# A change to a kernel

A Trainium2 kernel in Tile. Each change is traced through the code before it is run; then its result is given, and at the end why.

## The inputs

From the reference program:

~~~python
D_MODEL = 2048
BATCH = 1
SEQ = 256
DEPTH = 1
DA_HEADS = 8
DA_HEAD_DIM = 64
DA_V_DIM = 2 * DA_HEAD_DIM
NSA_HEADS = 16
NSA_KV_GROUPS = 4
NSA_HEADS_PER_GROUP = NSA_HEADS // NSA_KV_GROUPS
NSA_HEAD_DIM = 64
CMP_BLOCK = 32
CMP_STRIDE = 16
CMP_HIDDEN = 256
SLC_BLOCK = 64
SLC_TOPK = 16
N_LOCAL_BLOCKS = 2
WINDOW = 512
Q_BLOCK = 128
REL_BUCKETS = 32
REL_MAX_DIST = 128
REL_HEADS = DA_HEADS + NSA_HEADS
PEER_HEADS = 8
PEER_NKEYS = 128
PEER_EXPERTS = PEER_NKEYS * PEER_NKEYS
PEER_KEY_DIM = 128
PEER_TOPK = 16
PEER_CHUNK = 128
DN_ALPHA = (2 * DEPTH) ** 0.25
DN_BETA = (8 * DEPTH) ** -0.25
LN_EPS = 1e-5
NEG = -1e30
FORCE_SCORE = 1e4
DA_QK_W = DA_HEADS * 2 * DA_HEAD_DIM
DA_V_W = DA_HEADS * DA_V_DIM
NSA_Q_W = NSA_HEADS * NSA_HEAD_DIM
NSA_KV_W = NSA_KV_GROUPS * NSA_HEAD_DIM
NSA_GATE_W = 3 * NSA_HEADS
IN_SIZES = (DA_QK_W, DA_QK_W, DA_V_W, NSA_Q_W, NSA_KV_W, NSA_KV_W, NSA_KV_W, NSA_KV_W, NSA_KV_W, NSA_KV_W, NSA_GATE_W, D_MODEL, D_MODEL)
~~~

The reference program's inputs, by name, type and shape:

~~~text
x: float32 [1, 256, 2048]
w_in: float32 [1, 2048, 9776]
da_lam_q: float32 [1, 2, 64]
da_lam_k: float32 [1, 2, 64]
da_subln_g: float32 [1, 128]
cmp_pe_k: float32 [1, 32, 64]
cmp_w1_k: float32 [1, 2048, 256]
cmp_w2_k: float32 [1, 256, 64]
cmp_pe_v: float32 [1, 32, 64]
cmp_w1_v: float32 [1, 2048, 256]
cmp_w2_v: float32 [1, 256, 64]
w_branch_da: float32 [1, 1024, 2048]
w_branch_nsa: float32 [1, 1024, 2048]
w_out: float32 [1, 2048, 2048]
ln1_g: float32 [1, 2048]
ln1_b: float32 [1, 2048]
peer_wq: float32 [1, 2048, 1024]
peer_subkey1: float32 [1, 128, 64]
peer_subkey2: float32 [1, 128, 64]
peer_u: float32 [1, 16384, 2048]
peer_v: float32 [1, 16384, 2048]
ln2_g: float32 [1, 2048]
ln2_b: float32 [1, 2048]
rel_bias: float32 [32, 24]
~~~

## The kernel

This version passes the check below. Parts that the changes do not touch are left out, as marked.

~~~python
import math
from contextlib import ExitStack
import numpy as np
import concourse.bass as bass
import concourse.tile as tile
from concourse import mybir
from concourse._compat import with_exitstack
F32 = mybir.dt.float32
F32R = mybir.dt.float32r
F16 = mybir.dt.float16
U32 = mybir.dt.uint32
I32 = mybir.dt.int32
AF = mybir.ActivationFunctionType
OP = mybir.AluOpType
AX = mybir.AxisListType
PSUM = bass.MemoryType.PSUM
DRAM = bass.MemoryType.DRAM
S = 256
D = 2048
KT = 16
HALF = 1024
ALPHA = 2.0 ** 0.25
EPS = 1e-5
BIG = 3.0e38
NEG = -1e30
NCB = 15
NCAND = 50
I2 = 128
GSCALE = 2.0 ** 14
GCOST = 1.2
WARM = 12
CHUNKS = (
    ("qd0", "T", 512), ("qd1", "T", 512), ("kd0", "T", 512), ("kd1", "T", 512),
    ("vd0", "N", 512), ("vd1", "N", 512), ("cc", "T", 512), ("kk", "T", 512),
# ... lines 35 to 38 left out
CAND_SEGS = ((0, 1, 16), (1, 1, 8), (2, 1, 5), (3, 1, 4), (4, 1, 3), (5, 3, 2), (8, 8, 1))
def dap(t, offset, ap):
    return bass.AP(tensor=t.tensor, offset=t.offset + offset, ap=ap)
class Stream:
    def __init__(self, nc, pool, nraw, nsplit):
        self.nc = nc
        self.pool = pool
        self.nraw = nraw
        self.nsplit = nsplit
        self.jobs = []
        self.raw = {}
        self.parts = {}
        self.loaded = 0
        self.split_to = 0
        self.pos = 0
        self.cap = None
        self.depth = 2
    def add(self, src, width, kind="split", dest=None):
        self.jobs.append((src, width, kind, dest))
    def load_to(self, n):
        while self.loaded < min(n, len(self.jobs)):
            src, width, _, _ = self.jobs[self.loaded]
            t = self.pool.tile([128, HALF], F32, name="raw", bufs=self.nraw)
            self.nc.sync.dma_start(t[:, :width], src)
            self.raw[self.loaded] = t
            self.loaded += 1
    def split_upto(self, n, sub=None):
        sub = sub or self.nc.vector
        while self.split_to < min(n, len(self.jobs), self.cap or n):
            i = self.split_to
            self.load_to(i + 1)
            _, width, kind, dest = self.jobs[i]
            raw = self.raw.pop(i)
            if kind == "split":
                his, los = [], []
                nb = 1 if width <= 512 else 2
                w = width // nb
                for b in range(nb):
                    hi = self.pool.tile([128, 512], F32R, name="hi", bufs=self.nsplit)
                    lo = self.pool.tile([128, 512], F32R, name="lo", bufs=self.nsplit)
                    r = raw[:, b * w:b * w + w]
                    self.nc.scalar.copy(hi[:, :w], r)
                    sub.tensor_tensor(lo[:, :w], r, hi[:, :w].bitcast(F32), op=OP.subtract)
                    his.append(hi[:, :w])
                    los.append(lo[:, :w])
                self.parts[i] = (his, los)
            elif kind == "dest":
                hv, lv = dest()
                self.nc.scalar.copy(hv, raw[:, :width])
                sub.tensor_tensor(lv, raw[:, :width], hv.bitcast(F32), op=OP.subtract)
                self.parts[i] = None
            else:
                self.parts[i] = (raw,)
            self.split_to += 1
    def take(self):
        i = self.pos
        self.pos += 1
        self.split_upto(i + 1)
        return self.parts.pop(i)
    def ahead(self):
        self.split_upto(self.pos + self.depth)
        self.load_to(self.split_to + self.nraw)
@with_exitstack
def block_kernel(ctx, tc, x, xT, w_in, rel_bias, onehot, lamq, lamk, subln_g, pe, w1, w2k, w2v, cmask,
                 wbda, wbnsa, wout, ln1_gT, ln1_bT, ln1_g, ln1_b, wq, subk, u, v, ln2_g, ln2_b, out):
    nc = tc.nc
    V, A, PE, GP = nc.vector, nc.scalar, nc.tensor, nc.gpsimd
    ctx.enter_context(tc.manual_schedule())
    const = ctx.enter_context(tc.tile_pool(name="const", bufs=1))
    stream = ctx.enter_context(tc.tile_pool(name="stream", bufs=3))
    dram = ctx.enter_context(tc.tile_pool(name="dram", bufs=1, space=DRAM))
    psctx = ExitStack()
    ps = psctx.enter_context(tc.tile_pool(name="ps", bufs=1, space=PSUM))
    W = Stream(nc, stream, 3, 6)
    deferred = []
    late = []
    slots = []
    state = {"c": 0.0}
    def flush(every=False):
        for q in (deferred, late) if every else (deferred,):
            for f in q:
                f()
            q.clear()
    def step(fn, credit=1.0):
        part = W.take()
        flush()
        now, late[:] = list(late), []
        state["c"] = min(state["c"] + credit, 2.0)
        post = None
        while credit and slots and state["c"] > 0 and post is None:
            cost, pre, post = slots.pop(0)
            state["c"] -= cost
            if pre:
                pre()
        for f in now:
            f()
        W.ahead()
        fn(*(part or ()))
        if post:
            post()
    def drain():
        flush(True)
        while slots:
            _, pre, post = slots.pop(0)
            if pre:
                pre()
            if post:
                post()
            flush()
    def bg(cost, pre, post=None):
        slots.append((cost, pre, post))
    def bank(name, bufs):
        return ps.tile([128, 512], F32, name=name, bufs=bufs)
    def mm(o, a, b, start, stop):
        PE.matmul(o, a, b, start=start, stop=stop, skip_group_check=True)
    def mm_T(bk, his, los, mh, ml, k0, klast):
        for a, (h, l) in enumerate(zip(his, los)):
            k = k0 + a
            for cb in range(4):
                o = bk[cb // 2][:, 256 * (cb % 2):256 * (cb % 2) + 256]
                cs = slice(128 * cb, 128 * cb + 128)
                mm(o, h[:, cs], mh[:, k, :], k == 0 and cb % 2 == 0, False)
                mm(o, h[:, cs], ml[:, k, :], False, False)
                mm(o, l[:, cs], mh[:, k, :], False, k == klast)
    def mm_N(bk, his, los, sh, sl, k0, tiles, kfirst=0, klast=15):
        for a, (h, l) in enumerate(zip(his, los)):
            k = k0 + a
            for t in tiles:
                ts = slice(128 * t, 128 * t + 128)
                mm(bk[t], sh[:, k, ts], h, k == kfirst, False)
                mm(bk[t], sh[:, k, ts], l, False, False)
                mm(bk[t], sl[:, k, ts], h, False, k == klast)
    def halves(pair):
        return [[t[:, 0:512], t[:, 512:1024]] for t in pair]
    def identity(pool):
        t = pool.tile([128, 128], F32, name="ident")
        GP.memset(t, 0.0)
        GP.affine_select(out=t, in_=t, compare_op=OP.not_equal, fill=1.0, base=0,
                         pattern=[[-1, 128]], channel_multiplier=1)
        return t
    eps = const.tile([128, 1], F32, name="eps")
    V.memset(eps, EPS)
    bias_d = dram.tile([24, 383], F32, name="bias_d")
    skew_d = dram.tile([24, 128, 383], F32, name="skew_d")
    h_d = dram.tile([128, 2, D], F32, name="h_d")
    act_d = dram.tile([I2 // 2, 128, 512], F32, name="act_d")
    pL = ExitStack()
    lp = pL.enter_context(tc.tile_pool(name="lp", bufs=1))
    ident = identity(lp)
    warm = bank("tp", 1)
    for _ in range(WARM):
        mm(warm[:, 0:128], ident, ident, True, True)
    pX = ExitStack()
    xp = pX.enter_context(tc.tile_pool(name="xp", bufs=1))
    pA = ExitStack()
    xhi = xp.tile([128, KT, S], F32R, name="xhi")
    xlo = xp.tile([128, KT, S], F32R, name="xlo")
    def x_job(k, n):
        W.add(dap(xT, k * S, [[KT * S, 128], [1, n * S]]), n * S, "dest",
              lambda: [t[:, k:k + n, :].rearrange("p a b -> p (a b)") for t in (xhi, xlo)])
        plan.append(("x", None, 0, 0, n // 4))
    plan = []
    off = 0
    for name, form, width in CHUNKS:
        for j in range(8):
            if off == 0:
                x_job(0, 2)
                for b in range(2):
                    W.add(dap(w_in, 512 * b, [[1024, 128], [1, 512]]), 512)
                    plan.append((name, form, width, 0, b))
                x_job(2, 2)
            else:
                if name == "qd0" and j % 2 == 0:
                    x_job(2 * j, 4)
                W.add(dap(w_in, off, [[2 * width, 128], [1, 2 * width]]), 2 * width)
                plan.append((name, form, width, j, 0))
            off += 256 * width
            if name == "qn1":
                W.add(dap(w1, j * 128 * 1024, [[1024, 128], [1, 1024]]), 1024, "raw")
                plan.append(("w1", None, j // 4, j % 4, 0))
    for n in range(4):
        for br, wt in ((0, wbda), (1, wbnsa)):
            for j in range(4):
                W.add(dap(wt, (n * 4 + j) * 128 * 1024, [[1024, 128], [1, 1024]]), 1024)
    hold = {}
    for n in range(4):
        for j in range(8):
            W.add(dap(wout, (n * 8 + j) * 128 * 1024, [[1024, 128], [1, 1024]]), 1024,
                  *(("dest", lambda j=j: hold[j]) if n == 3 and j < 6 else ()))
    for n in range(2):
        for j in range(8):
            W.add(dap(wq, (n * 8 + j) * 128 * 1024, [[1024, 128], [1, 1024]]), 1024,
                  *(("dest", lambda: hold["q"]) if n == 0 and j == 3 else ()))
    for i2 in range(I2):
        for j in range(2):
            W.add(dap(u, (2 * i2 + j) * 128 * 1024, [[1024, 128], [1, 1024]]), 1024)
    W.load_to(3)
    ap_ = pA.enter_context(tc.tile_pool(name="attn", bufs=1))
    early = lp.tile([128, 4096], F32, name="gd")
    relb = ap_.tile([64, 24], F32, name="relb")
    oneh = early[0:64, 0:383]
    GP.memset(relb, NEG)
    GP.dma_start(relb[0:32, :], rel_bias)
    GP.dma_start(oneh, onehot)
    brow = early[0:24, 384:767]
    def bias_mm():
        bps = bank("lg", 2)
        PE.matmul(bps[0:24, 0:383], relb, oneh, start=True, stop=True)
        deferred.append(lambda: V.tensor_copy(brow, bps[0:24, 0:383]))
    def bias_skew(k):
        if k == 0:
            nc.sync.dma_start(bias_d, brow)
        else:
            nc.sync.dma_start(skew_d[6 * k - 6:6 * k],
                              dap(bias_d, 383 * 6 * (k - 1), [[383, 6], [0, 128], [1, 383]]))
    for _ in range(12):
# ... lines 255 to 258 left out
        bg(4, lambda k=k: bias_skew(k))
    def bcast(dst, src, n):
        GP.dma_start(dst, dap(src, 0, [[0, 128], [1, n]]))
    lq = early[:, 768:896]
    lk = early[:, 896:1024]
    gsub = ap_.tile([128, 128], F32, name="gsub")
# ... lines 265 to 267 left out
    cm = ap_.tile([128, 2, 2, NCB], F32, name="cm")
    GP.dma_start(cm, cmask)
    pet = ap_.tile([128, 2, 16], F32, name="pet")
    GP.dma_start(pet, pe)
    w2ks = ap_.tile([128, 2, 128], F32, name="w2ks")
    w2vs = ap_.tile([128, 2, 64], F32, name="w2vs")
# ... lines 274 to 276 left out
    nlam = ap_.tile([128, 1], F32, name="nlam")
    lsum = ap_.tile([128, 2], F32, name="lsum")
    lam_init = 0.8 - 0.6 * math.exp(0.0)
    def lam():
        V.tensor_tensor(lq, lq, lk, op=OP.mult)
        V.tensor_reduce(out=lsum, in_=lq.rearrange("p (a b) -> p a b", a=2), op=OP.add, axis=AX.X)
        A.activation(lsum, lsum, AF.Exp)
        V.tensor_tensor(nlam, lsum[:, 1:2], lsum[:, 0:1], op=OP.subtract)
        V.tensor_scalar(nlam, nlam, -lam_init, None, op0=OP.add)
    bg(1, lam)
    qdT = ap_.tile([128, 8, S], F32, name="qdT")
    kdT = ap_.tile([128, 8, S], F32, name="kdT")
    qs = [ap_.tile([128, 8, S], F32R, name=f"qs{i}") for i in range(2)]
    vd = ap_.tile([128, 2, 1024], F32, name="vd")
    khi = ap_.tile([128, 4, 2, S], F32R, name="khi")
    klo = ap_.tile([128, 4, 2, S], F32R, name="klo")
    vm = ap_.tile([128, 2, 560], F32, name="vm")
    cT = early[:, 1024:2048].rearrange("p (a s) -> p a s", a=4)
    AT = [early[:, 2048 + 1024 * i:2048 + 1024 * i + 960].rearrange("p (a g c) -> p a g c", a=16, g=4)
          for i in range(2)]
    gt = {}
    hidK = ap_.tile([128, 2, 4, NCB], F32, name="hidK")
    hidV = ap_.tile([128, 2, 4, 4, 32], F32, name="hidV")
    kcT = ap_.tile([128, 4, 2, 16], F32, name="kcT")
    vcb = ap_.tile([128, 4, 256], F32, name="vcb")
    on = lp.tile([128, 2, D], F32, name="r1")
# ... lines 303 to 305 left out
    gsig = ap_.tile([128, 2, 48], F32, name="gsig")
# ... lines 307 to 309 left out
    def evac_T(name, acc, *bs):
        for b in bs:
# ... lines 312 to 327 left out
            elif name[0] == "g":
                nm = "gd" if name[1] < "4" else "gn"
                if nm not in gt:
                    gt[nm] = lp.tile([128, KT, S], F32, name=nm)
                k = 4 * (int(name[1]) % 4) + 2 * b
                A.copy(gt[nm][:, k:k + 2, :], src)
            elif name == "kk":
                for o in range(2):
                    here, there = slice(64 * o, 64 * o + 64), slice(64 - 64 * o, 128 - 64 * o)
                    A.copy(khi[here, o::2, b, :], src[here])
                    V.tensor_tensor(klo[here, o::2, b, :], src[here], khi[here, o::2, b, :].bitcast(F32),
                                    op=OP.subtract)
                    for kt in (khi, klo):
                        GP.tensor_copy(kt[there, o::2, b, :], kt[here, o::2, b, :])
            else:
                A.copy(cT[:, 2 * b:2 * b + 2, :], src)
        if name == "cc" and 1 in bs:
            for i, (kv, g) in enumerate([(kv, g) for kv in range(2) for g in range(4)]):
                slots.insert(i, (0.6, lambda kv=kv, g=g: build_AT(kv, g), None))
    def evac_N(name, width, acc):
        for t in range(2):
            dst = vd if name[1] == "d" else vm
            k = int(name[2]) * width
            A.copy(dst[:, t, k:k + width], acc[t][:, :width])
        if name == "vm1":
            A.activation(gsig, vm[:, :, 512:560], AF.Exp, scale=-1.0)
            V.tensor_scalar(gsig, gsig, 1.0, None, op0=OP.add)
            V.reciprocal(gsig, gsig)
    def build_AT(kv, g):
        src = cT[64 * (g % 2):64 * (g % 2) + 64, 2 * kv + g // 2, :]
        for jj in range(2):
            s = bass.AP(tensor=src.tensor, offset=src.offset + jj, ap=[list(src.ap[0]), [2, 16], [16, NCB]])
            V.tensor_tensor(AT[kv][64 * jj:64 * jj + 64, :, g, :], s,
                            pet[64 * jj:64 * jj + 64, kv, :, None].to_broadcast([64, 16, NCB]), op=OP.add)
    tbs = {}
    def load_tb(h):
        if h < 24 and h not in tbs:
            t = ap_.tile([128, S], F32, name="tb", bufs=4)
            GP.dma_start(t, dap(skew_d, h * 128 * 383 + 127, [[382, 128], [1, S]]))
            tbs[h] = t
    units = [("da", h) for h in range(8)] + [(br, h) for h in range(16) for br in ("slc", "win")]
    ust = {}
    def u_logits(un):
        kind, h = un
        st = ust.setdefault(un, {})
        if kind == "da":
            load_tb(h)
            load_tb(h + 1)
# ... lines 376 to 396 left out
    def u_softmax(un):
        kind, h = un
# ... lines 399 to 402 left out
        nm = ap_.tile([128, 4], F32, name="nm", bufs=3)
        sm = ap_.tile([128, 4], F32, name="sm", bufs=6)
        st["P"] = []
        for m, lg in enumerate(st["lg"]):
            P = ap_.tile([128, 384], F32, name="P", bufs=4)
# ... lines 408 to 414 left out
        rs = ap_.tile([128, 4], F32, name="rs", bufs=6)
        V.reciprocal(rs[:, 0:2 * n], sm[:, 0:2 * n])
        if kind == "da":
            c = ap_.tile([128, 2], F32, name="cda", bufs=3)
# ... lines 419 to 432 left out
    def u_trans(un):
        st = ust[un]
        tp = bank("tp", 1)
        P = st["P"][0]
        for b in range(3):
            PE.transpose(tp[:, 128 * b:128 * b + 128], P[:, 128 * b:128 * b + 128], ident)
        st["tp"] = tp
    def u_evac(un):
        st = ust[un]
        wt = ap_.tile([128, 384], F32, name="wt", bufs=3)
        if un[1] % 2 == 0:
            A.copy(wt, st["tp"][:, 0:384])
        else:
            V.tensor_copy(wt, st["tp"][:, 0:384])
        st["wt"] = wt
    def u_pv(un):
        kind, h = un
        st = ust[un]
        if kind == "da":
            n, vv, c0 = 128, vd, h * 128
        else:
            n, vv, c0 = 64, vm, (0 if kind == "slc" else 256) + (h // 4) * 64
        pv = bank("pv", 1)
        wt = st["wt"]
        mm(pv[:, n:2 * n], wt[:, 0:128], vv[:, 0, c0:c0 + n], True, False)
        mm(pv[:, n:2 * n], wt[:, 128:256], vv[:, 1, c0:c0 + n], False, True)
        mm(pv[:, 0:n], wt[:, 256:384], vv[:, 0, c0:c0 + n], True, True)
        st["pv"] = pv
    def u_out(un):
        kind, h = un
        st = ust.pop(un)
        rs, pv = st["rs"], st["pv"]
        for t in range(2):
            r = rs[:, 1 - t:2 - t]
            if kind == "da":
                V.tensor_scalar(o_sb[:, t, h * 128:h * 128 + 128], pv[:, t * 128:t * 128 + 128], r, None, op0=OP.mult)
            else:
                d = n_sb[:, t, h * 64:h * 64 + 64]
                V.scalar_tensor_tensor(d, pv[:, t * 64:t * 64 + 64], r, d, op0=OP.mult, op1=OP.add)
    def pipeline(us, pace):
        n = len(us)
        for k in range(n + 5):
            def pre(k=k):
                if 0 <= k - 1 < n:
                    u_softmax(us[k - 1])
                if 0 <= k - 3 < n:
                    u_evac(us[k - 3])
                if 0 <= k - 5 < n:
                    u_out(us[k - 5])
            def post(k=k):
                if 0 <= k < n:
                    u_logits(us[k])
                if 0 <= k - 2 < n:
                    u_trans(us[k - 2])
                if 0 <= k - 4 < n:
                    u_pv(us[k - 4])
            bg(pace, pre, post)
    def da_finish():
        st = {}
        def squares(t):
            if t == 0:
                st["sq"] = ap_.tile([128, 2, 1024], F32, name="vd")
                st["ss"] = ap_.tile([128, 2, 8], F32, name="ss")
            sq = st["sq"][:, t, :]
            V.tensor_tensor(sq, o_sb[:, t, :], o_sb[:, t, :], op=OP.mult)
            V.tensor_reduce(out=st["ss"][:, t, :], in_=sq.rearrange("p (h e) -> p h e", h=8), op=OP.add, axis=AX.X)
        def rms():
            ss = st["ss"]
            A.activation(ss, ss, AF.Sqrt, scale=1.0 / 128.0, bias=eps)
            V.reciprocal(ss, ss)
            V.tensor_scalar(ss, ss, 1.0 - lam_init, None, op0=OP.mult)
        def scale(t):
            ov = o_sb[:, t, :].rearrange("p (h e) -> p h e", h=8)
            V.tensor_tensor(ov, ov, st["ss"][:, t, :, None].to_broadcast([128, 8, 128]), op=OP.mult)
            V.tensor_tensor(ov, ov, gsub[:, None, :].to_broadcast([128, 8, 128]), op=OP.mult)
        bg(2, lambda: squares(0))
        bg(2, lambda: squares(1))
        bg(1, rms)
        bg(2, lambda: scale(0))
        bg(2, lambda: scale(1))
    def to_T(src, hi, lo):
        def part(b):
            tp = bank("tp", 1)
            for a in range(2):
                for t in range(2):
                    PE.transpose(tp[:, 256 * a + 128 * t:256 * a + 128 * t + 128],
                                 src[:, t, (2 * b + a) * 128:(2 * b + a) * 128 + 128], ident)
            def ev():
                tv = tp.rearrange("p (a s) -> p a s", a=2)
                A.copy(hi[:, 2 * b:2 * b + 2, :], tv)
                V.tensor_tensor(lo[:, 2 * b:2 * b + 2, :], tv, hi[:, 2 * b:2 * b + 2, :].bitcast(F32),
                                op=OP.subtract)
            deferred.append(ev)
        return part
    hps = {}
    def w1_step(kv, j, raw):
        if j == 0:
            hps[kv] = bank("acc", 4)
        wv = raw.rearrange("p (a n) -> p a n", a=4)
        for a in range(4):
            jt = 4 * j + a
            for b in range(2):
                mm(hps[kv][:, 64 * b:64 * b + 60], wv[:, a, 128 * b:128 * b + 128],
                   AT[kv][:, jt, :, :], jt == 0 and b == 0, jt == 15)
        if j == 3:
            late.append(lambda: w1_evac(kv))
    def w1_evac(kv):
        src = hps[kv][:, 0:128].rearrange("p (b n) -> p b n", b=2)[:, :, 0:60]
        if kv == 0:
            A.activation(hidK, src.rearrange("p b (g c) -> p b g c", g=4), AF.Gelu_apprx_tanh)
        else:
            hv = ap_.tile([128, 2, 60], F32, name="hv")
            A.activation(hv, src, AF.Gelu_apprx_tanh)
            for b in range(2):
                V.tensor_copy(hidV[:, b, :, :, 0:NCB],
                              hv[:, b, :].rearrange("p (g c) -> p g c", g=4)[:, :, None, :]
                              .to_broadcast([128, 4, 4, NCB]))
    def cmp_kv():
        p = bank("tp", 1)
        for b in range(2):
            mm(p[:, 0:60], w2ks[:, b, :], hidK[:, b, :, :], b == 0, b == 1)
        for g in range(4):
            for b in range(2):
                mm(p[:, 64 + 64 * g:128 + 64 * g], hidV[:, b, g, :, :], w2vs[:, b, :], False, b == 1)
        def ev():
            for o in range(2):
                here = slice(64 * o, 64 * o + 64)
                V.tensor_copy(kcT[here, :, o, 0:NCB], p[here, 0:60].rearrange("p (g c) -> p g c", g=4))
            for r in range(4):
                V.tensor_copy(vcb[32 * r:32 * r + 32, :, 64 * r:64 * r + 64],
                              p[32 * r:32 * r + 32, 64:320].rearrange("p (g d) -> p g d", g=4))
        deferred.append(ev)
    cst = {}
    def cmp_logits():
        lg = bank("lg", 2)
        for t in range(2):
            for hp in range(8):
                mm(lg[:, t * 256 + hp * 32:t * 256 + hp * 32 + 32],
                   qnT[:, hp // 4, hp % 4, t * 128:t * 128 + 128], kcT[:, hp // 2, :, :], True, True)
        cst["lg"] = lg.rearrange("p (t h c) -> p t h c", t=2, h=16)
    def cmp_softmax():
        Pc = ap_.tile([128, 2, 16, 32], F32, name="hidV")
        GP.memset(Pc, 0.0)
        mx = ap_.tile([128, 2, 16], F32, name="cmx")
# ... lines 577 to 586 left out
    def cmp_weights():
        Pc, mx = cst["P"], cst["r"]
        for t in range(2):
            p1 = Pc[:, t, :, 0:NCB]
            V.tensor_tensor(p1, p1, cm[:, t, 1, None, :].to_broadcast([128, 16, NCB]), op=OP.mult)
            V.tensor_reduce(out=mx[:, t, :], in_=p1, op=OP.add, axis=AX.X)
        V.tensor_scalar(mx, mx, 1e-30, None, op0=OP.max)
        V.reciprocal(mx, mx)
        for t in range(2):
            V.tensor_tensor(mx[:, t, :], mx[:, t, :],
                            gsig[:, t, :].rearrange("p (h b) -> p h b", b=3)[:, :, 0], op=OP.mult)
    def cmp_trans(t):
        tp = bank("tp", 1)
        for b in range(4):
            PE.transpose(tp[:, 128 * b:128 * b + 128],
                         cst["P"][:, t, 4 * b:4 * b + 4, :].rearrange("p a b -> p (a b)"), ident)
        def ev():
            cw = ap_.tile([128, 512], F32, name="cw")
            A.copy(cw, tp)
            cst["w"] = cw
        deferred.append(ev)
    def cmp_pv(t, b):
        pv = bank("pv", 1)
        for a in range(2):
            g = 2 * b + a
            mm(pv[:, 256 * a:256 * a + 256], cst["w"][:, 128 * g:128 * g + 128], vcb[:, g, :], True, True)
        def ev():
            V.tensor_tensor(n_sb[:, t, 512 * b:512 * b + 512].rearrange("p (h d) -> p h d", h=8),
                            pv.rearrange("p (h d) -> p h d", h=8),
                            cst["r"][:, t, 8 * b:8 * b + 8, None].to_broadcast([128, 8, 64]), op=OP.mult)
        deferred.append(ev)
    parts = {}
    def parts_of(nm, tags):
        parts[nm] = [ap_.tile([128, 8, S], F32R, name=tag) for tag in tags]
    acc = {}
    for name, form, width, j, half in plan:
        if name == "x":
            step(lambda: None, half)
            continue
        if name == "w1":
            step(lambda raw, kv=width, jj=j: w1_step(kv, jj, raw), 0)
            continue
        if name == "cc" and j == 1:
            pipeline(units[:8], 2.9)
            da_finish()
            bg(1, lambda: parts_of("a", ("qdT", "kdT")))
            for b in range(4):
                bg(1, None, lambda b=b: to_T(o_sb, *parts["a"])(b))
        if name == "g0" and j == 0:
            bg(1, None, cmp_kv)
            bg(1, None, cmp_logits)
# ... lines 638 to 647 left out
        if form == "T":
            def fn(hi, lo, j=j, half=half):
                if j == 0 and half == 0:
                    acc["b"] = [bank("acc", 4) for _ in range(2)]
                mm_T(acc["b"], hi, lo, xhi, xlo, 2 * j + half, 15)
            step(fn, 0.5 if name == "qd0" and j == 0 else 1)
            if j == 7:
                def ev(name=name, b=acc["b"]):
                    evac_T(name, b, 0)
                    late.append(lambda: evac_T(name, b, 1))
                late.append(ev)
        else:
            def fn(hi, lo, j=j, width=width):
                if j == 0:
                    acc["b"] = [bank("acc", 4) for _ in range(2)]
                mm_N([b[:, :width] for b in acc["b"]], hi, lo, xhi, xlo, 2 * j, (0, 1))
# ... lines 664 to 666 left out
    mhi = xp.tile([128, KT, S], F32R, name="xhi")
    mlo = xp.tile([128, KT, S], F32R, name="xlo")
    def gates(nm, n, b):
        return gt[nm][:, 4 * n + 2 * b:4 * n + 2 * b + 2, :]
    def sigmoids(nm, n):
        g = gt[nm][:, 4 * n:4 * n + 4, :]
        A.activation(g, g, AF.Sigmoid)
    def merge_a(n, bk):
        sigmoids("gd", n)
        for b in range(2):
            gd = gates("gd", n, b)
            V.tensor_tensor(gd, bk[b].rearrange("p (a s) -> p a s", a=2), gd, op=OP.mult)
    def merge_b(n, bk, b):
        gd, gn = gates("gd", n, b), gates("gn", n, b)
        V.tensor_tensor(gn, bk[b].rearrange("p (a s) -> p a s", a=2), gn, op=OP.mult)
        V.tensor_tensor(gd, gd, gn, op=OP.add)
    def merge_parts(n, b):
        k = 4 * n + 2 * b
        gd = gates("gd", n, b)
        A.copy(mhi[:, k:k + 2, :], gd)
        V.tensor_tensor(mlo[:, k:k + 2, :], gd, mhi[:, k:k + 2, :].bitcast(F32), op=OP.subtract)
    def merge(n, bk):
        bg(1, lambda: [sigmoids("gn", n), merge_b(n, bk, 0)])
        bg(1, lambda: [merge_b(n, bk, 1), merge_parts(n, 0)])
        bg(1, lambda: merge_parts(n, 1))
    for n in range(4):
        for br in range(2):
# ... lines 694 to 697 left out
            for j in range(4):
                def fn(hi, lo, j=j):
                    mm_T(bk, hi, lo, shi, slo, 2 * j, 7)
                step(fn)
# ... lines 702 to 707 left out
    r1 = lp.tile([128, 2, D], F32, name="r1")
    xt = lp.tile([128, 2, D], F32, name="gd")
# ... lines 710 to 713 left out
    st1 = const.tile([128, 2, 4, 6], F32, name="st")
    pH = ExitStack()
    hp = pH.enter_context(tc.tile_pool(name="hold", bufs=1))
    for j in range(2, 6):
        hold[j] = [hp.tile([128, HALF], F32R, name=f"h{x}{j}") for x in "hl"]
    hgn = lp.tile([128, 4, HALF], F32R, name="gn")
# ... lines 720 to 722 left out
    g1T = const.tile([128, KT], F32, name="g1T")
    b1T = const.tile([128, KT], F32, name="b1T")
    GP.dma_start(g1T, ln1_gT)
    GP.dma_start(b1T, ln1_bT)
    def residual(r, st, h, bk, t, n):
        d = r[:, t, n * 512:n * 512 + 512]
        V.scalar_tensor_tensor(d, h[:, t, n * 512:n * 512 + 512], ALPHA, bk, op0=OP.mult, op1=OP.add)
        V.bn_stats(out=st[:, t, n, :], in_=d)
    W.cap = W.pos + 33
    for n in range(4):
        bk = [bank("acc", 4) for _ in range(2)]
        def out_mm(j, hi, lo, ts_, bk=bk, **flags):
            mm_N(bk, hi, lo, mhi, mlo, 2 * j, ts_, **flags)
        for j in range(8):
            def fn(*parts, j=j):
                if n == 3:
                    hold[j] = parts or halves(hold[j])
                out_mm(j, *(parts or hold[j]), (0, 1) if n < 3 else (0,))
# ... lines 741 to 745 left out
    def stats(st, t):
        mv = const.tile([128, 2], F32, name="mv", bufs=2)
        rstd = const.tile([128, 1], F32, name="rstd", bufs=2)
        V.bn_aggr(out=mv, in_=st[:, t, :, :].rearrange("p a b -> p (a b)"))
        A.activation(rstd, mv[:, 1:2], AF.Sqrt, bias=eps)
        V.reciprocal(rstd, rstd)
        return mv, rstd
    def norm(t):
        residual(r1, st1, xt, bk[t], t, 3)
        mv, rstd = stats(st1, t)
        for n in range(4):
            d = r1[:, t, n * 512:n * 512 + 512]
            V.tensor_scalar(d, d, mv[:, 0:1], rstd, op0=OP.subtract, op1=OP.mult)
    norm(0)
    pY = ExitStack()
    yp = pY.enter_context(tc.tile_pool(name="yp", bufs=1, side="right"))
    yhi = yp.tile([128, KT, S], F32R, name="yhi")
    ylo = yp.tile([128, KT, S], F32R, name="ylo")
    def y_trans(t):
        tps = []
        for c in range(4):
            tp = bank(*(("lg", 2) if c < 2 else ("tp", 1) if c == 2 else ("pv", 1)))
            for a in range(4):
                PE.transpose(tp[:, 128 * a:128 * a + 128], r1[:, t, (4 * c + a) * 128:(4 * c + a) * 128 + 128], ident)
            tps.append(tp)
        return tps
    def y_parts(t, tps, sub_eng):
        def sub(c, yt):
            h, l = [y[:, 4 * c:4 * c + 4, 128 * t:128 * t + 128] for y in (yhi, ylo)]
            sub_eng.tensor_tensor(l, yt, h.bitcast(F32), op=OP.subtract)
        last = None
        for c, tp in enumerate(tps):
            yt = hp.tile([128, 4, 128], F32, name="yt", bufs=2)
# ... lines 779 to 790 left out
    def out_1(js):
        for j in js:
            out_mm(j, *hold[j], (1,), kfirst=12, klast=11)
    out_1((6, 7, 0, 1))
    W.cap, W.depth = None, 2
# ... lines 796 to 812 left out
    slotT = yp.tile([128, 4, S], F16, name="slotT")
    tk = pT.enter_context(tc.tile_pool(name="tk", bufs=1, side="right"))
    gb = lp.tile([128, 2, D], F32, name="gd")
    def rows_of(dst, src, q):
        c = slice(HALF * q, HALF * q + HALF)
        GP.dma_start(dst[:, c], dap(src, HALF * q, [[0, 128], [1, HALF]]))
    for i, src in enumerate((ln1_g, ln1_b)):
# ... lines 820 to 823 left out
    iota = tk.tile([128, 64], F32, name="iota")
    GP.iota(iota, pattern=[[1, 64]], base=0, channel_multiplier=0, allow_small_or_imprecise_dtypes=True)
    sk = tk.tile([128, 256], F32, name="sk")
# ... lines 827 to 829 left out
    sc = tk.tile([128, 2, 8, 256], F32, name="sc")
    vv = tk.tile([128, 2, 8, 2, 16], F32, name="vv")
    ix = tk.tile([128, 2, 8, 2, 16], U32, name="ix")
    ixf = tk.tile([128, 2, 8, 2, 16], F32, name="ixf")
    cand = tk.tile([128, 2, 8, NCAND], F32, name="cand")
    cid = tk.tile([128, 2, 8, NCAND], F32, name="cid")
    best = tk.tile([128, 2, 8, 16], F32, name="best")
    pos = tk.tile([128, 2, 8, 16], U32, name="pos")
    posf = tk.tile([128, 2, 8, 16], F32, name="posf")
    eid = tk.tile([128, 2, 8, 16], F32, name="eid")
    eidi = tk.tile([128, 2, 8, 16], I32, name="eidi")
    sel = tk.tile([128, 3, 2, 128], F32, name="sel")
    gsum = tk.tile([128, 2, 8], F32, name="gsum")
    qrow = tk.tile([128, 2, 512], F32, name="qrow")
    qts = {}
    def h_rows():
        for t in range(2):
            for n in range(4):
                c = slice(n * 512, n * 512 + 512)
                d = r1[:, t, c]
                GP.tensor_tensor(d, d, gb[:, 0, c], op=OP.mult)
                GP.tensor_tensor(d, d, gb[:, 1, c], op=OP.add)
            GP.dma_start(h_d[:, t, :], r1[:, t, :])
    def q_rows():
        qts[0] = tk.tile([128, 4, S], F32, name="qt", bufs=2)
        for t in range(2):
            A.copy(qrow[:, t, :], bkq[t])
    def q_trans(t):
        tp = bank("tp", 1)
        for a in range(4):
            PE.transpose(tp[:, 128 * a:128 * a + 128], qrow[:, t, 128 * a:128 * a + 128], ident_k)
        deferred.append(lambda: A.copy(qts[0][:, :, 128 * t:128 * t + 128], tp.rearrange("p (a s) -> p a s", a=4)))
    def q_evac(bk):
        qts[1] = tk.tile([128, 4, S], F32, name="qt", bufs=2)
        for b in range(2):
            A.copy(qts[1][:, 2 * b:2 * b + 2, :], bk[b].rearrange("p (a s) -> p a s", a=2))
    def scores(h):
        lg = bank("lg", 2)
        for t in range(2):
            mm(lg[:, 256 * t:256 * t + 256], qts[h // 4][:, h % 4, 128 * t:128 * t + 128], sk, True, True)
        deferred.append(lambda: A.copy(sc[:, :, h, :], lg.rearrange("p (t n) -> p t n", t=2)))
    def top16(items):
        for src, o, i in items:
            V.max(out=o[:, 0:8], in_=src)
        ws = []
        for src, o, i in items:
            V.max_index(out=i[:, 0:8], in_max=o[:, 0:8], in_values=src)
            w = tk.tile([128, 128], F32, name="wk", bufs=4)[:, 0:src.shape[-1]]
            V.match_replace(out=w, in_to_replace=o[:, 0:8], in_values=src, imm_value=-BIG)
            ws.append(w)
        for (src, o, i), w in zip(items, ws):
            V.max(out=o[:, 8:16], in_=w)
        for (src, o, i), w in zip(items, ws):
            V.max_index(out=i[:, 8:16], in_max=o[:, 8:16], in_values=w)
    def key_top(h, t):
        top16([(sc[:, t, h, 128 * b:128 * b + 128], vv[:, t, h, b, :], ix[:, t, h, b, :]) for b in range(2)])
# ... lines 886 to 888 left out
        for src, dst in ((vv, cand), (ixf, cid)):
# ... lines 890 to 902 left out
    def cand_top(t, h):
        top16([(cand[:, t, k, :], best[:, t, k, :], pos[:, t, k, :]) for k in (h, h + 1)])
    eqs = {}
    def pick(t, h):
        if h == 0:
            V.tensor_copy(posf[:, t], pos[:, t])
        eq = tk.tile([128, 16, NCAND], F32, name="eq", bufs=2)
# ... lines 910 to 931 left out
    def sel_T(t):
        tp = bank("tp", 1)
        for c in range(3):
            PE.transpose(tp[:, 128 * c:128 * c + 128], sel[:, c, t, :], ident_k)
        def ev():
            ts = slice(128 * t, 128 * t + 128)
            A.copy(slotT[:, 0:2, ts], tp[:, 0:256].rearrange("p (c s) -> p c s", c=2))
            A.activation(slotT[:, 2, ts], tp[:, 256:384], AF.Copy, scale=GSCALE)
            V.scalar_tensor_tensor(slotT[:, 3, ts], tp[:, 256:384], GSCALE, slotT[:, 2, ts],
                                   op0=OP.mult, op1=OP.subtract)
        deferred.append(ev)
# ... lines 943 to 945 left out
    HI = I2 // 2
    NP = I2 // 2
    def open_G(i):
        if i == 0:
            h_rows()
            pL.close()
        else:
            pT.close()
            gs["oh"] = pO.enter_context(tc.tile_pool(name="ohp", bufs=1, side="right"))
            gs["n0"] = len(stashed)
            keys = gs["keys"] = gs["oh"].tile([128, 128], F16, name="keys")
            GP.iota(keys, pattern=[[1, 128]], base=0, channel_multiplier=0, allow_small_or_imprecise_dtypes=True)
        gp = pG[i].enter_context(tc.tile_pool(name=f"gp{i}", bufs=1))
        gs["G", i] = gp.tile([128, HI, S], F32, name=f"G{i}")
# ... lines 960 to 978 left out
        bg(2.5, lambda t=t: cands(t))
# ... lines 980 to 983 left out
        bg(1.5, lambda t=t: gate(t))
        bg(0.5, None, lambda t=t: sel_T(t))
    def G_pair(p):
        q = p % (NP // 2)
        return gs["G", p // (NP // 2)][:, 2 * q:2 * q + 2, :].rearrange("p a s -> p (a s)")
    def g_onehot(q):
        oa = gs["oh"].tile([128, 4, 128], F16, name="oa", bufs=2)
        eq = gs["oh"].tile([128, 4, 128], F16, name="eq", bufs=1)
        ob = gs["oh"].tile([128, 2, 4, 128], F16, name="ob", bufs=2)
        key1, key2, ghi, glo = [slotT[:, c, 4 * q:4 * q + 4, None].to_broadcast([128, 4, 128]) for c in range(4)]
        keys = gs["keys"][:, None, :].to_broadcast([128, 4, 128])
        V.tensor_tensor(eq, keys, key2, op=OP.is_equal)
        GP.tensor_tensor(ob[:, 0], eq, ghi, op=OP.mult)
        GP.tensor_tensor(ob[:, 1], eq, glo, op=OP.mult)
        V.tensor_tensor(oa, keys, key1, op=OP.is_equal)
        gs[q] = (oa, ob)
    def g_mm(q):
        gps = bank("lg", 2)
        oa, ob = gs.pop(q)
        for k in range(4):
            for c in range(2):
                mm(gps[:, 128 * k:128 * k + 128], oa[:, k, :], ob[:, c, k, :], k == 0 and c == 0, c == 1)
        def ev():
            gv = gps.rearrange("p (t i) -> p i t", t=4)
            ts = slice(4 * q, 4 * q + 4)
            n0 = min(2 * gs["n0"], HI)
            g0, g1 = gs["G", 0], gs["G", 1]
            V.scalar_tensor_tensor(g0[:, 0:n0, ts], gv[:, 0:n0, :], 1.0 / GSCALE, g0[:, 0:n0, ts],
                                   op0=OP.mult, op1=OP.mult)
            if n0 < HI:
                A.activation(g0[:, n0:HI, ts], gv[:, n0:HI, :], AF.Copy, scale=1.0 / GSCALE)
            A.activation(g1[:, :, ts], gv[:, HI:I2, :], AF.Copy, scale=1.0 / GSCALE)
            if q == 63:
                gs["done"] = True
                pO.close()
# ... lines 1019 to 1021 left out
        bg(GCOST, lambda q=q: g_onehot(q) if q < 64 else None, lambda q=q: g_mm(q - 1) if q else None)
    stashed, spilled = [], []
    for p in range(NP):
        bk = bank("acc", 4)
        for b in range(2):
            for j in range(2):
                def fn(hi, lo, b=b, j=j):
                    o = bk[:, 256 * b:256 * b + 256]
                    for a in range(8):
                        k = 8 * j + a
                        h, l = [x[a // 4][:, 128 * (a % 4):128 * (a % 4) + 128] for x in (hi, lo)]
                        mm(o, h, yhi[:, k, :], k == 0 and b == 0, False)
                        mm(o, h, ylo[:, k, :], False, False)
                        mm(o, l, yhi[:, k, :], False, k == 15)
                step(fn)
        def ev(p=p, bk=bk):
            if ("G", 1) not in gs and p < NP // 2:
                A.activation(G_pair(p), bk, AF.Gelu_apprx_tanh)
                stashed.append(p)
                return
            act = yp.tile([128, 512], F32, name="act", bufs=1)
            A.activation(act, bk, AF.Gelu_apprx_tanh)
            if gs["done"]:
                V.tensor_tensor(G_pair(p), act, G_pair(p), op=OP.mult)
            else:
                A.dma_start(act_d[p], act)
                spilled.append(p)
# ... lines 1049 to 1052 left out
    held = [(NP - 2, 0), (NP - 2, 1), (NP - 1, 0), (NP - 1, 1)]
# ... lines 1054 to 1059 left out
    w0 = pG[2].enter_context(tc.tile_pool(name="w0", bufs=1))
    back = {}
    wsp = {}
    def reload(n):
        if n < NP and vorder[n] in spilled:
            t = wp.tile([128, 512], F32, name="back", bufs=3)
            GP.dma_start(t, act_d[vorder[n]])
            back[n] = t
    def wsplit(n):
        if n >= NP:
            return
        g = G_pair(vorder[n])
        if n in back:
            V.tensor_tensor(g, back.pop(n), g, op=OP.mult)
        pool, bufs = (wp, 3) if n else (w0, 1)
        whi = pool.tile([128, 512], F32R, name="whi", bufs=bufs)
        wlo = pool.tile([128, 512], F32R, name="wlo", bufs=bufs)
        A.copy(whi, g)
        V.tensor_tensor(wlo, g, whi.bitcast(F32), op=OP.subtract)
        wsp[n] = (whi, wlo)
# ... lines 1080 to 1084 left out
    vps = ctx.enter_context(tc.tile_pool(name="vps", bufs=1, space=PSUM, reuse_waits="tile"))
    wp = ctx.enter_context(tc.tile_pool(name="wp", bufs=1, side="right"))
    acc = [[vps.tile([128, 512], F32, name=f"o{t}{c}") for c in range(4)] for t in range(2)]
    second_half = [n for n in range(NP) if vorder[n] >= NP // 2]
    st2 = const.tile([128, 2, 4, 6], F32, name="st")
    fin = {}
    def open_tail():
        pG[1].close()
        fp = ctx.enter_context(tc.tile_pool(name="fp", bufs=1))
        fin["h"] = fp.tile([128, 2, D], F32, name="hb")
        fin["g"] = fp.tile([128, 2, D], F32, name="g2")
# ... lines 1096 to 1099 left out
        for i, src in enumerate((ln2_g, ln2_b)):
            for q in range(2):
                pieces.append(lambda i=i, src=src, q=q: rows_of(fin["g"][:, i, :], src, q))
        for n, b in held[:3]:
            for j in range(2):
                last_hold[n, b, j] = [fp.tile([128, HALF], F32R, name=f"v{x}{n}{b}{j}") for x in "hl"]
    pieces = []
    def v_mm(n, b, j, hi, lo, ts_, cs=(0, 1)):
        whi, wlo = wsp[n]
        first = n == 0 and b == 0
        last = n == NP - 1 and b == 1
        for t in ts_:
            ws = slice(256 * b + 128 * t, 256 * b + 128 * t + 128)
            for w, m, f, l in ((whi, hi, first, False), (whi, lo, False, False), (wlo, hi, False, last)):
                for c in cs:
                    mm(acc[t][2 * j + c], w[:, ws], m[c], f, l)
    for n in range(3):
        reload(n)
    for n in range(NP):
# ... lines 1119 to 1129 left out
                def fn(*parts):
                    if (n, b) in held:
                        parts = last_hold[n, b, j] = parts or halves(last_hold[n, b, j])
                    v_mm(n, b, j, *parts, (0,) if (n, b) in held else (0, 1))
# ... lines 1134 to 1137 left out
        if n == NP - 12:
            A.activation(const.tile([128, 1], F32, name="rstd", bufs=2), eps, AF.Sqrt)
# ... lines 1140 to 1143 left out
    def chunk(t, n):
        return h2[:, t, n * 512:n * 512 + 512], slice(n * 512, n * 512 + 512)
    def store(t, n):
        d, c = chunk(t, n)
        nc.sync.dma_start(out[t, :, c], d)
    def by_pool(t, n, mv, rstd):
        if n == 0:
            nmr = fin["n", t] = const.tile([128, 1], F32, name="nmr", bufs=2)
            V.scalar_tensor_tensor(nmr, mv[:, 0:1], -1.0, rstd, op0=OP.mult, op1=OP.mult)
        d, c = chunk(t, n)
        A.activation(d, d, AF.Identity, scale=rstd, bias=fin["n", t])
        GP.tensor_tensor(d, d, g2[:, 0, c], op=OP.mult)
        GP.tensor_tensor(d, d, g2[:, 1, c], op=OP.add)
        store(t, n)
    def by_dve(t, n, mv, rstd):
        d, c = chunk(t, n)
        V.scalar_tensor_tensor(d, d, mv[:, 0:1], g2[:, 0, c], op0=OP.subtract, op1=OP.mult)
        V.scalar_tensor_tensor(d, d, rstd, g2[:, 1, c], op0=OP.mult, op1=OP.add)
        store(t, n)
# ... lines 1163 to 1176 left out
_SHAPE = (1, 256, 2048)
def _tiles(w, width):
    w = np.asarray(w)
    K, N = w.shape
    return w.reshape(K // 256, 2, 128, N // width, width).transpose(3, 0, 2, 1, 4).reshape(-1)
def _buckets():
    n = np.maximum(255 - np.arange(383), 0)
    nf = np.maximum(n, 1).astype(np.float32)
    large = 16 + (np.log(nf / np.float32(16)) / np.float32(math.log(8)) * np.float32(16)).astype(np.int32)
    b = np.where(n < 16, n, np.minimum(large, 31))
    e = np.zeros((64, 383), np.float32)
    valid = 255 - np.arange(383) >= 0
    e[b[valid], np.arange(383)[valid]] = 1.0
    e[32, ~valid] = 1.0
    return e
def _cmask():
    q = np.arange(256).reshape(2, 128)
    ok = (np.arange(NCB)[None, None, :] * 16 + 31) <= q[:, :, None]
    m = np.stack([np.where(ok, 0.0, NEG), ok.astype(np.float64)], axis=2)
    return np.ascontiguousarray(m.transpose(1, 0, 2, 3)).astype(np.float32)
# ... lines 1197 to 1208 left out
    w1 = np.stack([i["cmp_w1_k"][0], i["cmp_w1_v"][0]])
# ... lines 1210 to 1238 left out
_ARGS = ["x", "xT", "w_in", "rel_bias", "onehot", "lamq", "lamk", "subln_g", "pe", "w1", "w2k", "w2v", "cmask",
         "wbda", "wbnsa", "wout", "ln1_gT", "ln1_bT", "ln1_g", "ln1_b", "wq", "subk", "u", "v", "ln2_g", "ln2_b"]
def kernel(**inputs):
# ... lines 1242 to 1246 left out
    for name in _ARGS:
        a = np.ascontiguousarray(laid[name])
        arrays[f"in_{name}_dram"] = a
        args.append(nc.dram_tensor(f"in_{name}_dram", a.shape, mybir.dt.from_np(a.dtype), kind="ExternalInput").ap())
    args.append(nc.dram_tensor("out_0_dram", (2, 128, D), F32, kind="ExternalOutput").ap())
# ... lines 1252 to 1256 left out
~~~

## The check

Each version is built for the chip and then run in the instruction-level simulator with its race detector on. The run must end, and the outputs must be finite and agree with the reference within bounds. A version can fail by a data race, a semaphore race, a deadlock, NaN or inf, wrong values, a read of memory that it has not written, or a refusal by the build. The simulator fills memory that was never written with NaN and refuses most reads of bytes that still belong to an earlier tile. Tile gives a tile its slot at its first write; tiles of one tag take their slots in the order in which the code first writes them, while other ready work may be reordered; a deadlock over slots is found when the kernel is built.

## Change 1, to the kernel above

~~~diff
--- before.py
+++ after.py
@@ -28,7 +28,7 @@
 I2 = 128
 GSCALE = 2.0 ** 14
 GCOST = 1.2
-WARM = 12
+WARM = 14
 CHUNKS = (
     ("qd0", "T", 512), ("qd1", "T", 512), ("kd0", "T", 512), ("kd1", "T", 512),
     ("vd0", "N", 512), ("vd1", "N", 512), ("cc", "T", 512), ("kk", "T", 512),
@@ -53,12 +53,13 @@
         self.pos = 0
         self.cap = None
         self.depth = 2
-    def add(self, src, width, kind="split", dest=None):
-        self.jobs.append((src, width, kind, dest))
+    def add(self, src, width, kind="split", dest=None, into=None):
+        self.jobs.append((src, width, kind, dest, into))
     def load_to(self, n):
         while self.loaded < min(n, len(self.jobs)):
-            src, width, _, _ = self.jobs[self.loaded]
-            t = self.pool.tile([128, HALF], F32, name="raw", bufs=self.nraw)
+            src, width, _, _, t = self.jobs[self.loaded]
+            if t is None:
+                t = self.pool.tile([128, HALF], F32, name="raw", bufs=self.nraw)
             self.nc.sync.dma_start(t[:, :width], src)
             self.raw[self.loaded] = t
             self.loaded += 1
@@ -67,7 +68,7 @@
         while self.split_to < min(n, len(self.jobs), self.cap or n):
             i = self.split_to
             self.load_to(i + 1)
-            _, width, kind, dest = self.jobs[i]
+            _, width, kind, dest, _ = self.jobs[i]
             raw = self.raw.pop(i)
             if kind == "split":
                 his, los = [], []
@@ -97,7 +98,13 @@
         return self.parts.pop(i)
     def ahead(self):
         self.split_upto(self.pos + self.depth)
-        self.load_to(self.split_to + self.nraw)
+        self.load_ahead()
+    def load_ahead(self):
+        n, free = self.split_to, self.nraw
+        while n < len(self.jobs) and (free or self.jobs[n][4] is not None):
+            free -= self.jobs[n][4] is None
+            n += 1
+        self.load_to(n)
 @with_exitstack
 def block_kernel(ctx, tc, x, xT, w_in, rel_bias, onehot, lamq, lamk, subln_g, pe, w1, w2k, w2v, cmask,
                  wbda, wbnsa, wout, ln1_gT, ln1_bT, ln1_g, ln1_b, wq, subk, u, v, ln2_g, ln2_b, out):
@@ -195,8 +202,10 @@
     xlo = xp.tile([128, KT, S], F32R, name="xlo")
     def x_job(k, n):
         W.add(dap(xT, k * S, [[KT * S, 128], [1, n * S]]), n * S, "dest",
-              lambda: [t[:, k:k + n, :].rearrange("p a b -> p (a b)") for t in (xhi, xlo)])
+              lambda: [t[:, k:k + n, :].rearrange("p a b -> p (a b)") for t in (xhi, xlo)],
+              xraw[:, k * S:(k + n) * S])
         plan.append(("x", None, 0, 0, n // 4))
+    xraw = lp.tile([128, KT * S], F32, name="gn")
     plan = []
     off = 0
     for name, form, width in CHUNKS:
@@ -214,7 +223,7 @@
                 plan.append((name, form, width, j, 0))
             off += 256 * width
             if name == "qn1":
-                W.add(dap(w1, j * 128 * 1024, [[1024, 128], [1, 1024]]), 1024, "raw")
+                W.add(dap(w1, j * 128 * 1024, [[1024, 128], [1, 1024]]), 1024)
                 plan.append(("w1", None, j // 4, j % 4, 0))
     for n in range(4):
         for br, wt in ((0, wbda), (1, wbnsa)):
@@ -232,7 +241,7 @@
     for i2 in range(I2):
         for j in range(2):
             W.add(dap(u, (2 * i2 + j) * 128 * 1024, [[1024, 128], [1, 1024]]), 1024)
-    W.load_to(3)
+    W.load_ahead()
     ap_ = pA.enter_context(tc.tile_pool(name="attn", bufs=1))
     early = lp.tile([128, 4096], F32, name="gd")
     relb = ap_.tile([64, 24], F32, name="relb")
@@ -294,6 +303,8 @@
     cT = early[:, 1024:2048].rearrange("p (a s) -> p a s", a=4)
     AT = [early[:, 2048 + 1024 * i:2048 + 1024 * i + 960].rearrange("p (a g c) -> p a g c", a=16, g=4)
           for i in range(2)]
+    AThi = []
+    ATlo = [t.bitcast(F32R) for t in AT]
     gt = {}
     hidK = ap_.tile([128, 2, 4, NCB], F32, name="hidK")
     hidV = ap_.tile([128, 2, 4, 4, 32], F32, name="hidV")
@@ -344,6 +355,8 @@
         if name == "cc" and 1 in bs:
             for i, (kv, g) in enumerate([(kv, g) for kv in range(2) for g in range(4)]):
                 slots.insert(i, (0.6, lambda kv=kv, g=g: build_AT(kv, g), None))
+            for kv in range(2):
+                slots.insert(8 + kv, (1.0, lambda kv=kv: split_AT(kv), None))
     def evac_N(name, width, acc):
         for t in range(2):
             dst = vd if name[1] == "d" else vm
@@ -359,6 +372,12 @@
             s = bass.AP(tensor=src.tensor, offset=src.offset + jj, ap=[list(src.ap[0]), [2, 16], [16, NCB]])
             V.tensor_tensor(AT[kv][64 * jj:64 * jj + 64, :, g, :], s,
                             pet[64 * jj:64 * jj + 64, kv, :, None].to_broadcast([64, 16, NCB]), op=OP.add)
+    def split_AT(kv):
+        if kv == 0:
+            t = lp.tile([128, 4096], F32R, name="gn")
+            AThi.extend(t[:, 960 * i:960 * i + 960].rearrange("p (a g c) -> p a g c", a=16, g=4) for i in range(2))
+        A.copy(AThi[kv], AT[kv])
+        GP.tensor_tensor(ATlo[kv], AT[kv], AThi[kv].bitcast(F32), op=OP.subtract)
     tbs = {}
     def load_tb(h):
         if h < 24 and h not in tbs:
@@ -525,28 +544,39 @@
             deferred.append(ev)
         return part
     hps = {}
-    def w1_step(kv, j, raw):
+    def w1_step(kv, j, his, los):
         if j == 0:
             hps[kv] = bank("acc", 4)
-        wv = raw.rearrange("p (a n) -> p a n", a=4)
+        o = hps[kv][0:60, 0:256]
         for a in range(4):
             jt = 4 * j + a
-            for b in range(2):
-                mm(hps[kv][:, 64 * b:64 * b + 60], wv[:, a, 128 * b:128 * b + 128],
-                   AT[kv][:, jt, :, :], jt == 0 and b == 0, jt == 15)
+            h, l = [w[a // 2][:, 256 * (a % 2):256 * (a % 2) + 256] for w in (his, los)]
+            ah, al = [t[:, jt, :, :] for t in (AThi[kv], ATlo[kv])]
+            mm(o, ah, h, jt == 0, False)
+            mm(o, ah, l, False, False)
+            mm(o, al, h, False, jt == 15)
         if j == 3:
             late.append(lambda: w1_evac(kv))
     def w1_evac(kv):
-        src = hps[kv][:, 0:128].rearrange("p (b n) -> p b n", b=2)[:, :, 0:60]
-        if kv == 0:
-            A.activation(hidK, src.rearrange("p b (g c) -> p b g c", g=4), AF.Gelu_apprx_tanh)
-        else:
+        hid = early[0:60, 1024 + 256 * kv:1280 + 256 * kv]
+        A.copy(hid, hps[kv][0:60, 0:256])
+        bg(1, None, lambda: w1_trans(kv, hid))
+    def w1_trans(kv, hid):
+        tp = bank("tp", 1)
+        for b in range(2):
+            PE.transpose(tp[:, 60 * b:60 * b + 60], hid[:, 128 * b:128 * b + 128], ident[0:60, 0:60])
+        src = tp[:, 0:120].rearrange("p (b n) -> p b n", b=2)
+        def ev():
+            if kv == 0:
+                A.activation(hidK, src.rearrange("p b (g c) -> p b g c", g=4), AF.Gelu_apprx_tanh)
+                return
             hv = ap_.tile([128, 2, 60], F32, name="hv")
             A.activation(hv, src, AF.Gelu_apprx_tanh)
             for b in range(2):
                 V.tensor_copy(hidV[:, b, :, :, 0:NCB],
                               hv[:, b, :].rearrange("p (g c) -> p g c", g=4)[:, :, None, :]
                               .to_broadcast([128, 4, 4, NCB]))
+        deferred.append(ev)
     def cmp_kv():
         p = bank("tp", 1)
         for b in range(2):
@@ -624,7 +654,7 @@
             step(lambda: None, half)
             continue
         if name == "w1":
-            step(lambda raw, kv=width, jj=j: w1_step(kv, jj, raw), 0)
+            step(lambda hi, lo, kv=width, jj=j: w1_step(kv, jj, hi, lo), 0)
             continue
         if name == "cc" and j == 1:
             pipeline(units[:8], 2.9)
~~~

### Trace

1. The hunks, in order:
- `WARM = 14`: two more warm matmuls into a `tp` bank.
- `Stream.add/load_to/split_upto`: jobs carry a fifth field `into`; a given view replaces the `raw` tile.
- `load_ahead`: counts only pool-backed jobs against `nraw`.
- `xraw`: `lp` tag `gn`, [128, 4096] F32, 16 KiB.
- w1 jobs become `split` (hi/lo F32R) instead of `raw`.
- `W.load_ahead()` replaces `W.load_to(3)`.
- `AThi` (list), `ATlo` (a bitcast of `AT`, inside `early`, tag `gd`).
- `evac_T` inserts two `split_AT` slots; `split_AT` takes a new `gn` tile.
- `w1_step` writes [60, 256] of an `acc` bank; `w1_evac` copies it into `early[0:60, 1024+256*kv:...]` and queues `w1_trans`, which transposes into `tp` and defers the Gelu.

2. Stream. The first jobs are x(0,2), w, w, x(2,2), w, then x(4,4) and onward. `load_ahead` from `split_to = 0`: x0 is free of charge, two w's leave `free = 1`, x(2,2) is free, the next w leaves 0, then `self.jobs[n][4] is not None` continues only over x jobs. At most three unsplit `raw` tiles stand against `bufs=3`. A view of width n*S taken as `t[:, :width]` fits. Unpacks are all five-wide. This closes.

3. Tag `gn`: `xraw`, then the `split_AT` tile, then `gt["gn"]`, then `hgn`. `xraw` is last read by the x splits inside `qd0`; `split_AT` comes after `cc`. The AThi tile is read by w1 steps in `qn1`; `gt["gn"]` is first written when a chunk `g4` or later is evacuated. It is 1920 of 4096 columns, same size as the tag. Nothing conflicts as long as `qn1` precedes `g4`, an order that lies in the left-out lines but which `cmp_kv` at `g0` needs.

4. Numbers of the w1 product: `ah` is [128, 60], `h` is `w[a // 2][:, 256*(a%2):...]`, so four jt per 1024 columns; output [60, 256] within one bank, start at jt 0, stop at jt 15. `ATlo` is written in place element by element from `AT` by GpSimd, all in SBUF. `AThi` precedes it through `A.copy`. The transpose of [60, 128] by `ident[0:60, 0:60]` gives [128, 60], and 120 columns fit `tp`. These shapes are right.

5. `hid` overlays `cT` (columns 1024:1536 of `early`). `cT` is read by the eight `build_AT` slots, all ahead of `split_AT`, thus before the w1 matmuls and `w1_evac`. The overwrite is within one tile, so the write waits on those reads.

6. Does the read of `hid` come before `early` loses its slot? `early` is `lp.tile(..., name="gd")` with `bufs=1`, and `evac_T` for g0..g3 makes `gt[nm] = lp.tile([128, KT, S], F32, name=nm)` with `nm = "gd"`. Before the change the last reader of `early` was the w1 matmul itself, in `qn1`. Now it is `w1_trans`, put by `bg(1, None, ...)` at the end of `slots`. Its place must be counted.

7. Queue ahead of it from `cc`, j = 1: `pipeline(units[:8], 2.9)` gives 13 slots, 37.7; `da_finish` 2+2+1+2+2 = 9; `parts_of` 1; four `to_T` slots 4. That is 51.7. At the head come eight `build_AT`, 4.8, and two `split_AT`, 2.0. Total 58.5 before `w1_trans(0)`, which is appended in mid `qn1`.

8. Credits: `state["c"] = min(state["c"] + credit, 2.0)`, so at the s-th credited step from `cc` j = 1 at most s + 1 have been given. w1 steps pass credit 0. A slot is popped only while `c > 0`, so `w1_trans(0)` needs s + 1 > 58.5, that is s ≥ 58. Older slots still queued, or the cap, only make it later.

9. Steps up to `g0`: `cc` 7, `kk` 8, and at most `vm0`, `vm1`, `qn0`, `qn1`, 32. The chunk list is partly left out, but the input widths sum to 9776: six 512 chunks, `cc`, `kk`, 560 for vm, 1024 for qn, eight gates of 512. So no further chunk exists, and at most 47 steps precede `g0`. `g0` j = 0 is s ≤ 48, j = 7 is s ≤ 55.

10. After `g0` j = 7, `late.append(ev)`; in the next step, s ≤ 56, `for f in now: f()` runs `evac_T("g0", b, 0)`, whose `A.copy(gt[nm][:, k:k + 2, :], src)` is the first write of the new `gd` tile. `w1_trans(0)` is emitted at s ≥ 58, and `w1_trans(1)` later still. The new tile's first write thus stands ahead of the last reads of `early` in program order.

11. Can the copy simply wait? Under `manual_schedule()` the written order holds on each engine. The ACT copy waits for the release of `early`, which depends on all its accessors, the PE transposes included. Those transposes stand behind g1 matmuls on PE, and these need `hi` tiles from `self.nc.scalar.copy`, which on ACT stand behind the waiting copy. The skill page on PSUM says the ScalarE queue is strict FIFO, and the one on TensorE says matmuls stay in program order. The cycle closes: ACT waits for PE, PE for ACT.

12. A second doubt: `cmp_kv` is queued at `g0` j = 0 before that step runs its `now` list. If `qn1` directly precedes `g0`, `w1_evac(1)` runs in that list, and `w1_trans(1)` lands behind `cmp_kv`, which reads `hidV` too early. The chunk order there is left out, so this stays possible only.

13. WARM: two more matmuls on the same bank, before any other use. Harmless.

14. Ranking: the `gd` slot cycle follows from printed costs with two steps' margin and holds for any order of the vm and qn chunks before `g0`; it would be met while slots are assigned in the build. The `cmp_kv` order is secondary. What could upset it is a drain in left-out lines 638 to 647. The forecast is a deadlock over the `gd` slot.

Verdict before the run: it deadlocks (chance of passing: 10 in 100).

### Result

The version deadlocked.

~~~text
DeadlockException: Deadlock detected!
Tile hidV_4480 (needed by I-4481, InstMemset from kernel.py::605) is waiting for a slot of tag 'hidV' (without tag= or offset=, a tile's tag is its name) of pool 'attn' (bufs=1); all of that tag's slots are held by hidV_144.
Tile gd_3952 (needed by I-3953, InstTensorCopy from kernel.py::344) is waiting for a slot of tag 'gd' (without tag= or offset=, a tile's tag is its name) of pool 'lp' (bufs=1); all of that tag's slots are held by gd_115.
Tile raw_3962 (needed by I-3963, InstDMACopy from kernel.py::63) is waiting for a slot of tag 'raw' (without tag= or offset=, a tile's tag is its name) of pool 'stream' (bufs=3); all of that tag's slots are held by raw_3853, raw_3887, raw_3924.
If the tiles on a line above must be live at the same time, raise bufs= for their tag or give some of them another tag.
  line 1282, in kernel: with tile.TileContext(nc) as tc:
~~~

## Trying a fix

Steps 6 to 11 found it: gd_3952 is the new gate tile, and gd_115 is `early`, still unread by `w1_trans`. The raw and hidV lines likely follow. The transposes must be written in `w1_evac`, in the idle columns of `hps[kv]`: a `tp` bank there could cut between `u_trans` and `u_evac`.

~~~diff
--- before.py
+++ after.py
@@ -561,7 +561,7 @@
         hid = early[0:60, 1024 + 256 * kv:1280 + 256 * kv]
         A.copy(hid, hps[kv][0:60, 0:256])
-        bg(1, None, lambda: w1_trans(kv, hid))
+        w1_trans(kv, hid)
     def w1_trans(kv, hid):
-        tp = bank("tp", 1)
+        tp = hps[kv][:, 256:376]
         for b in range(2):
             PE.transpose(tp[:, 60 * b:60 * b + 60], hid[:, 128 * b:128 * b + 128], ident[0:60, 0:60])
~~~

The last reads of `early` now stand one step after the last w1 step, before `evac_T` of g0, and the Gelu is flushed a step later, ahead of `cmp_kv`. Each `acc` bank lives slightly longer: two of qn1 plus `hps[0]` and `hps[1]` make four of four, and `hps[0]` is free before g0 needs two. The F32R products of 60 columns and the numerical bounds were hidden by the deadlock and remain the main risk. Chance of passing: 82 in 100.

The patched version was refused by the build.

~~~text
DOES NOT COMPILE: [INTERNAL_ERROR] [NCC_INLA001] Unhandled exception with message: === BIR verification failed ===
Reason: Instruction output is consumed by FP32r matmult I-2793 but is not rounded to FP32r
Instruction: I-119
Opcode: DMACopy
Instruction Source: (DMACopy: I-119)Source Kernel "kernel:"File "kernel.py",line 251
Output index: 0
Argument AP:
Access Pattern: [[4096,64],[1,383]]
Offset: 0
Memory Location: {gd_115}@SB<0,70816>(128x16384)#Internal DebugInfo: <gd_115||[128, 4096]>
[cut]
~~~

### A second try, on top of the first

The first fault is gone: the build gets past slot assignment, and a fault that the deadlock hid now shows. The message says that I-119, a DMA writing [64, 383] of gd_115, feeds FP32r matmult I-2793 without rounding; its tail is cut. That DMA is `GP.dma_start(oneh, onehot)` into `early`. It never touches columns 2048 and up, but `ATlo = [t.bitcast(F32R) for t in AT]` makes the w1 matmuls read gd_115 as F32R, and the verifier evidently holds every writer of that tile to the rule. The line set it off. A repair can give the low parts a tile whose writers all give F32R. The `gn` tile of `split_AT` is one: four views of 960 take 3840 of its 4096 columns. No other printed F32R operand is a view of `early`.

~~~diff
--- before.py
+++ after.py
@@ -305,5 +305,5 @@
           for i in range(2)]
     AThi = []
-    ATlo = [t.bitcast(F32R) for t in AT]
+    ATlo = []
     gt = {}
     hidK = ap_.tile([128, 2, 4, NCB], F32, name="hidK")
@@ -376,5 +376,7 @@
         if kv == 0:
             t = lp.tile([128, 4096], F32R, name="gn")
-            AThi.extend(t[:, 960 * i:960 * i + 960].rearrange("p (a g c) -> p a g c", a=16, g=4) for i in range(2))
+            for q, d in enumerate((AThi, ATlo)):
+                d.extend(t[:, 1920 * q + 960 * i:1920 * q + 960 * i + 960].rearrange("p (a g c) -> p a g c", a=16, g=4)
+                         for i in range(2))
         A.copy(AThi[kv], AT[kv])
         GP.tensor_tensor(ATlo[kv], AT[kv], AThi[kv].bitcast(F32), op=OP.subtract)
~~~

`A.copy` and the GpSimd subtraction are the only writers of the `gn` tile, both with F32R outputs, so gd_115 is no longer read by an F32R matmul. No space is added, and the tile's last readers stay the w1 matmuls, before `gt["gn"]`. The subtraction now leaves `AT` intact, which removes an in-place write. What remains is another build rule on the 60-column F32R products, or a numerical bound, neither yet exercised by a run. Chance of passing: 84 in 100.

The patched version passed the check.

The patched version passed, without a run on a chip. Both patches cure their faults, but no run tested the second alone. "must be written in `w1_evac`" is too strong: the head of `slots` with an `acc` bank should also do. The `tp` worry rests on the left-out chunk order. "make four of four" is false: `flush()` writes the last read of `hps[0]` before `hps[1]` opens.

## Why change 1 failed

The rule for the slot comes from the message and the code: a tag with one slot passes on only after its last reader, and that reader may not stand behind work that waits for the slot. Before the change the w1 matmuls themselves read `early` in `qn1`, so no paced queue stood between it and `gt["gd"]`.

The second rule comes from the refusal: as the message puts it, an instruction output consumed by an FP32r matmul, here that of a DMA from a kernel input, must be rounded to FP32r. The refused write and the low parts share no columns, so the build evidently judges the tile as a whole. `early` also takes plain F32 loads, and a bitcast view of it cannot meet the rule. Before the change the product read both operands as F32, so the rule did not apply. Low parts in the F32R tile that already holds the high parts meet it. In both versions the GpSimd subtraction writes the low parts with an F32R output, so the second patch meets the build's rule without changing the values that the matmuls read.

On a chip. The build stops while the instructions are being ordered, so no program exists and nothing reaches a chip.

The trace in hindsight. Steps 6 to 11 decided the first run, and they hold. The runs add a second fault, which the deadlock hid: step 4 weighed the shapes of the product and the in-place write, but not which other writes fill the tile behind `ATlo`. Step 12's doubt, that `w1_trans(1)` may land behind `cmp_kv`, was not proved by the `hidV` line. In the patched version the transposes are written inside `w1_evac` and no longer queue at all. Steps 3, 9 and 12 touched left-out lines; step 9 bounded the chunk count by widths instead.

To carry over. When a change moves the last read of a single-slot tile into a paced background queue, add up the cost queued ahead and compare it with the credits given before the tag's next tile is first written. When it also reads a tile as F32R, check every writer of that tile, not only those of the columns read.
